# Hybrid SSD, LRU and mixture-of-experts stream step with embedding gate

A Trainium2 kernel in raw Bass, and a series of changes to it. Each change is traced through the code, then its result is given.

The kernel runs one layer step over 384 tokens, 256 of a prompt and eight streams of 16: normalisation, an SSD branch, an LRU branch, a mixing projection, routed experts and a gated embedding at the end. Each engine has its own program, and semaphores alone order them; many semaphores start above zero through the `sem_inc` lines at the top of the vector program. In the SSD part, four groups of four head-pair blocks load a state into an `h0` buffer, transpose it on the tensor engine, update it on the vector engine and store it from the Pool queue. The expert part loops over `n_pass` passes, and the vector engine counts its combine steps in `comb_done`, nine per pass. The last part walks `units`, with slabs loaded by `load_ple`, gated on the scalar engine and added into `x_res` on the vector engine.

## The inputs

The reference program's inputs, by name, type and shape:

~~~text
x_prompt: float32 [1, 256, 2048]
x_sample: float32 [8, 16, 2048]
state_ssm: float32 [1, 8, 32, 64, 128]
state_ssm_conv: float32 [1, 8, 3, 3072]
state_lru: float32 [1, 8, 2048]
state_lru_conv: float32 [1, 8, 3, 2048]
p_prompt: float32 [1, 1, 256, 256]
p_sample: float32 [1, 8, 16, 256]
g_mix: float32 [1, 2048]
w_in: float32 [1, 2048, 13344]
conv_m_w: float32 [1, 4, 3072]
conv_m_b: float32 [1, 3072]
dt_bias: float32 [1, 32]
a_log: float32 [1, 32]
d_skip: float32 [1, 32]
g_ssm: float32 [1, 2048]
w_out_m: float32 [1, 2048, 2048]
conv_r_w: float32 [1, 4, 2048]
conv_r_b: float32 [1, 2048]
w_lru_a: float32 [1, 16, 128, 128]
b_lru_a: float32 [1, 2048]
w_lru_x: float32 [1, 16, 128, 128]
b_lru_x: float32 [1, 2048]
lru_lambda: float32 [1, 2048]
w_out_r: float32 [1, 2048, 2048]
w_o: float32 [1, 2048, 2048]
g_ffn: float32 [1, 2048]
w_router_group: float32 [1, 2048, 4]
b_router_group: float32 [1, 4]
w_router_expert: float32 [1, 2048, 32]
b_router_expert: float32 [1, 32]
w_exp_gate: float32 [1, 32, 2048, 512]
w_exp_up: float32 [1, 32, 2048, 512]
w_exp_down: float32 [1, 32, 512, 2048]
g_ple: float32 [1, 2048]
w_ple_gate: float32 [1, 2048, 2048]
w_ple: float32 [1, 256, 2048]
g_final: float32 [2048]
~~~

## The kernel

This version passes the check below. Parts that the changes do not touch are left out, as marked.

~~~python
import concourse.bass as bass
from concourse import mybir
from contextlib import ExitStack
PARAM_DMAS, CONSTS = 12, 14
SSD_LINKS, LRU_LINKS = 50, 23
D = 2048
KC = D // 128
SEQ, NSEQ, SLEN = 256, 8, 16
T = SEQ + NSEQ * SLEN
NT = T // 128
HEADS, HP, NST, GROUPS = 32, 64, 128, 4
HPG = HEADS // GROUPS
XBC = D + 2 * GROUPS * NST
TAPS = 4
HIST = TAPS - 1
PADDED = HIST + SEQ + NSEQ * (HIST + SLEN)
CONV = PADDED - HIST
S0 = SEQ + HIST
SPAD = SLEN + HIST
OFF_Z, OFF_X = 0, D
OFF_B, OFF_C = OFF_X + D, OFF_X + D + GROUPS * NST
OFF_DT = OFF_X + XBC
OFF_GY = OFF_DT + HEADS
OFF_XL = OFF_GY + D
OFF_GM = OFF_XL + D
OFF_GR = OFF_GM + D
EG, EPG = 4, 8
NE = EG * EPG
FF = D // 4
FC = FF // 128
SLOTS = 64
PASSES = T // SLOTS
PAIRS = NE // 2
COMB = 3 * NT
PLE = 256
EPS = 1e-6
SLAB = 256
SLABF = KC * SLAB
BIG = 1.0e30
P_GMIX, P_GFFN, P_GPLE, P_GSSM = 0, 16, 32, 48
P_BA, P_BX, P_LAM, P_CB = 64, 80, 96, 112
P_CW = 152
P_CR = P_CW + TAPS * 24
P_ROWS = P_CR + TAPS * 16
NCONV = 40
C_DT, C_CUM, C_DD, C_DDF = 0, 3, 6, 9
def hybrid_stream_step(nc, a, outs, scr):
    fp32, i32, bf16 = mybir.dt.float32, mybir.dt.int32, mybir.dt.bfloat16
    ALU, ACT, AX = mybir.AluOpType, mybir.ActivationFunctionType, mybir.AxisListType
# ... lines 50 to 53 left out
    with ctx:
        arena = ctx.enter_context(nc.sbuf_tensor("arena", [128, 53200], fp32))
        banks = [ctx.enter_context(nc.psum_tensor(f"bank{i}", [128, 512], fp32)) for i in range(8)]
        def sem(name):
            return ctx.enter_context(nc.semaphore(name))
        class Region:
            def __init__(self, start, size):
                self.at, self.end = start, start + size
            def take(self, n, parts=128):
                self.at += n
                assert self.at <= self.end, (self.at, self.end)
                return arena[0:parts, self.at - n:self.at]
        def v3(ap, x):
            return ap.rearrange("p (x y) -> p x y", x=x)
        RING, RA, RY, RH, RT = 0, 6 * SLABF, 6 * SLABF + 6144, 6 * SLABF + 2 * 6144, 6 * SLABF + 3 * 6144
# ... lines 69 to 72 left out
        Y = v3(arena[:, RY:RY + 6144], KC)
        H = v3(arena[:, RH:RH + 6144], KC)
# ... lines 75 to 95 left out
        under = Region(RT + keep.at - RT, 6144)
        raw = [under.take(PADDED) for _ in range(2)]
        acc = [under.take(PADDED) for _ in range(2)]
        rs = Region(3 * SLABF, 3 * SLABF)
        decay = v3(rs.take(HPG * T), HPG)
        growth = v3(rs.take(4 * T), 4)
        xsT = v3(rs.take(4 * T), 4)
        x_dt = v3(rs.take(NT * 512), NT)
        x_dd = v3(rs.take(NT * 512), NT)
        h0 = [v3(r.take(NSEQ * NST), NSEQ) for r in (rs, rs, under, under)]
        x_ddf = rs.take(512)
        hT0 = rs.take(512)
        rh = Region(RH, 6144)
        h0T = v3(rh.take(NSEQ * 128), NSEQ)
        Bseg = v3(rh.take(NSEQ * NST), NSEQ)
        BT, CT = rh.take(T), rh.take(T)
        Btok = v3(rh.take(NT * NST), NT)
        cbm = v3(rh.take(NT * 128), NT)
        pst = v3(rh.take(512), 4)
# ... lines 115 to 119 left out
        lw = v3(slot[2][:, 0:1024], 8)
        rm = Region(3 * SLABF, SLABF)
        sg_m, sg_r, t_m, t_r = ([rm.take(T) for _ in range(2)] for _ in range(4))
        rd = Region(3 * SLABF, SLABF)
        dt4, sel = slot[5][:, 1024:1024 + T], slot[5][:, 1024 + T:1024 + T + HEADS]
        dtT, dA, cumT, ddT, dtmp, dtmp2, rmask = (rd.take(T, 32) for _ in range(7))
        ddfT = rd.take(128, 32)
        dcol = rd.take(8, 32)
        w_dt = v3(slot[5][:, 512:512 + KC * HEADS], KC)
        nrm = [slot[4][:, 0:D], slot[4][:, D:2 * D], arena[:, under.at - D:under.at]]
        squares = slot[5][:, 2048:2048 + D]
        skip_rows = slot[5][:, 1024 + T + HEADS:1024 + T + 2 * HEADS]
        prow = v3(slot[5][:, 0:384], 3)
        consts_ready = sem("consts_ready")
        params_in = sem("params_in")
        setup_in, hist_in, gmix_in = sem("setup_in"), sem("hist_in"), sem("gmix_in")
        n_rc, dt_link = sem("n_rc"), sem("dt_link")
        dt_part, dt_sel, tok_ready = sem("dt_part"), sem("dt_sel"), sem("tok_ready")
        x_loaded = [sem(f"x_loaded{t}") for t in range(NT)]
# ... lines 139 to 143 left out
        dt_tr, cum_stored = sem("dt_tr"), sem("cum_stored")
        slab_loaded = [sem("slab_loaded0"), sem("slab_loaded1")]
        side_loaded = sem("side_loaded")
        proj_done, proj_free = sem("proj_done"), sem("proj_free")
        conv_done, silu_done = sem("conv_done"), sem("silu_done")
        cum_loaded, seg_ready, exp_done = sem("cum_loaded"), sem("seg_ready"), sem("exp_done")
        aux_done, aux_evac, w_ready = sem("aux_done"), sem("aux_evac"), sem("w_ready")
        hT0_done, hT0_evac = sem("hT0_done"), sem("hT0_evac")
        pst_done, pst_evac, pst_stored = sem("pst_done"), sem("pst_evac"), sem("pst_stored")
        h0_loaded, h0_tr, h0T_evac = [sem(f"h0_loaded{j}") for j in range(4)], sem("h0_tr"), sem("h0T_evac")
        y_mm, y_free, y_done, y_act = sem("y_mm"), sem("y_free"), sem("y_done"), sem("y_act")
        st_mm, hn_done, hn_stored = sem("st_mm"), sem("hn_done"), sem("hn_stored")
        dch = sem("dch")
        l_ex = sem("l_ex")
        l_mm, l_sig, l_la, l_at, l_w, l_s, l_done = (sem("l_mm"), sem("l_sig"), sem("l_la"), sem("l_at"),
                                                     sem("l_w"), sem("l_s"), sem("l_done"))
        rs_mm, rs_ms, rs_rt = sem("rs_mm"), sem("rs_ms"), sem("rs_rt")
        mix_mm, mix_sig, mix_done = sem("mix_mm"), sem("mix_sig"), sem("mix_done")
        x_again, wo_mm, wo_done = sem("x_again"), sem("wo_mm"), sem("wo_done")
        tails_T, tails_evac, tails_stored = sem("tails_T"), sem("tails_evac"), sem("tails_stored")
        xn2T = Y
        GATE_AT, UP_AT, DOWN_AT = 2 * SLABF, 4 * SLABF, 0
        ssq = v3(sm[:, 176:176 + 8 * NT], NT)
        rr = Region(RH + 2816, 2560)
        w_r = v3(rr.take(KC * 36), KC)
        rbias = rr.take(36)
        L = v3(rr.take(NT * 36), NT)
        em, c1, oh1, oh2, rankm, em2 = (v3(rr.take(NT * NE), NT) for _ in range(6))
# ... lines 172 to 204 left out
        YCUT = 1280
# ... lines 206 to 232 left out
        def staging(n):
            return nrm[n % 3]
        def cols(w, at):
            return w[0, :, ds(at, SLAB)].rearrange("(k p) c -> p k c", p=128)
        class Chain:
            def __init__(self, eng, s):
                self.eng, self.s, self.base, self.k = eng, s, 0, 0
            def __call__(self, ins):
                self.k += 1
                ins.then_inc(self.s, 1)
                self.eng.wait_ge(self.s, self.base + self.k)
            def loop(self, i, per):
                self.start = self.base + self.k
                self.base, self.k = self.start + i * per, 0
            def end(self, trips, per):
                assert self.k == per, self.k
                self.base, self.k = self.start + trips * per, 0
        def ridx_col(k, t):
            return ridx[:, k * NT + t:k * NT + t + 1]
        def spread(ap, n):
            return ap.unsqueeze(len(ap.shape)).broadcast_to(list(ap.shape) + [n])
        def spread_mid(ap, n):
            return ap.unsqueeze(1).broadcast_to([ap.shape[0], n] + list(ap.shape[1:]))
        def streams(ap):
            return ap[:, SEQ:T].rearrange("p (b t) -> p b t", t=SLEN)
        def pstreams(ap):
            return ap[:, S0:PADDED].rearrange("p (b t) -> p b t", t=SPAD)
# ... lines 260 to 266 left out
        def _(sp):
            sp.wait_ge(consts_ready, 1)
            sp.dma_start(prow[0:16, 0, :], a["g_mix"].rearrange("o (c p) -> (o c) p", p=128)).then_inc(gmix_in, 16)
            for t in range(NT):
                src = a["x_prompt"][0, t * 128:(t + 1) * 128, :] if t < 2 else a["x_sample"].rearrange("b s d -> (b s) d")
                sp.dma_start(x_in[:, t, :], src).then_inc(x_loaded[t], 16)
            def load_slab(parity, w, at, used, count):
                sp.wait_ge(used, count)
                sp.sem_inc(wait_stop, 1)
                sp.dma_start(slab[parity], cols(w, at)).then_inc(slab_loaded[parity], 16)
            def ssd_loads(g):
                sp.wait_ge(proj_done, 10 * g + 1)
                for n, off in enumerate((OFF_B, OFF_C)):
                    sp.dma_start(slab[2][:, :, n * 128:(n + 1) * 128],
                                 w_in[0, :, ds(g * NST + off, NST)].rearrange("(k p) c -> p k c", p=128)).then_inc(side_loaded, 16)
                load_slab(0, w_in, g * 512 + OFF_X, proj_done, 10 * g + 1)
                load_slab(1, w_in, g * 512 + OFF_X + SLAB, proj_done, 10 * g + 2)
# ... lines 284 to 327 left out
            def load_expert(e, n):
                for i in range(3):
                    sp.wait_ge(e_step, n * 4 + (1, 2, 4)[i])
                    load_part(e, i)
# ... lines 332 to 341 left out
            sp.wait_ge(pass_ready, 1)
            n_pass = sp.value_load(npass_i[0:1, 0:1], min_val=1, max_val=PASSES)
            with sp.Fori(1, n_pass * NE) as n:
                sp.wait_ge(comb_done, (n // NE) * COMB + COMB + 1)
                sp.sem_inc(wait_stop, 1)
                load_expert(n % NE, n)
            sp.wait_ge(e_step, n_pass * (4 * NE) + 2)
            sp.sem_inc(wait_stop, 1)
            def load_ple(i, h):
                sp.dma_start(ple_slab[i % 2][h], cols(a["w_ple_gate"], i * 512 + h * SLAB)).then_inc(pslab[2 * (i % 2) + h], 16)
            load_ple(0, 0)
            sp.dma_start(w_ple_sb, a["w_ple"][0].rearrange("(k p) c -> p k c", p=128)).then_inc(ple_in, 16)
            load_ple(0, 1)
            for h in range(2):
                sp.wait_ge(comb_done, n_pass * COMB + 1 + 3 * (h + 1))
                sp.sem_inc(wait_stop, 1)
                load_ple(1, h)
            sp.wait_ge(comb_done, n_pass * COMB + 1 + COMB)
            sp.sem_inc(wait_stop, 1)
            sp.dma_start(gfin, a["g_final"].partition_broadcast(128)).then_inc(gfin_in, 16)
            for i in range(2, 4):
# ... lines 363 to 370 left out
        def _(pool):
            pool.memset(slot[5][:, 0:384], 0.0).then_inc(consts_ready, 1)
            pool.memset(ident, 0.0).then_inc(consts_ready, 1)
            pool.memset(ones, 1.0).then_inc(consts_ready, 1)
            pool.memset(convmem[:, :, 0:HIST], 0.0).then_inc(consts_ready, 1)
            pool.dma_start(hist_rows[:, 0:XBC], a["state_ssm_conv"][0].rearrange("b k c -> (b k) c")).then_inc(hist_in, 16)
            pool.dma_start(hist_rows[:, XBC:XBC + D], a["state_lru_conv"][0].rearrange("b k c -> (b k) c")).then_inc(hist_in, 16)
            pool.dma_start(sm[:, 0:128], a["state_lru"][0].rearrange("b (c p) -> (b c) p", p=128)).then_inc(hist_in, 16)
            pool.wait_ge(consts_ready, 4)
            pool.affine_select(out=ident, in_=ident, compare_op=ALU.not_equal, fill=1.0, base=0,
# ... lines 381 to 385 left out
            pool.affine_select(out=stream_of, in_=ones[:, 0:NSEQ], compare_op=ALU.is_ge, fill=0.0, base=0,
                               pattern=[[-SLEN, NSEQ]], channel_multiplier=1).then_inc(consts_ready, 1)
            pool.wait_ge(consts_ready, 8)
            pool.affine_select(out=stream_of, in_=stream_of, compare_op=ALU.is_ge, fill=0.0, base=SLEN - 1,
                               pattern=[[SLEN, NSEQ]], channel_multiplier=-1).then_inc(consts_ready, 1)
            pool.affine_select(out=v3(causal[:, 1, :], NSEQ), in_=v3(causal[:, 0, :], NSEQ), compare_op=ALU.is_ge,
                               fill=0.0, base=0, pattern=[[-SLEN, NSEQ], [0, SLEN]], channel_multiplier=1).then_inc(consts_ready, 1)
            pool.memset(rmask, 1.0).then_inc(consts_ready, 1)
            pool.wait_ge(consts_ready, 11)
# ... lines 395 to 398 left out
            pool.dma_start(dcol[:, 0:1], a["dt_bias"].rearrange("o h -> h o")).then_inc(setup_in, 16)
            pool.dma_start(dcol[:, 1:2], a["a_log"].rearrange("o h -> h o")).then_inc(setup_in, 16)
            pool.dma_start(skip_rows, a["d_skip"][0].partition_broadcast(128)).then_inc(setup_in, 16)
            pool.wait_ge(dt_step, 3)
            pool.dma_start(acum_d, cumT).then_inc(cum_stored, 16)
            def load_h0(jj, parity):
                pool.dma_start(h0[parity], a["state_ssm"][0].rearrange("b (c h) p n -> (h p) c b n", h=2)[:, ds(jj, 1)].rearrange("q o b n -> q (o b) n")
                               ).then_inc(h0_loaded[parity], 16)
            pool.wait_ge(dt_tr, 1)
            for j in range(4):
                load_h0(j, j)
            def store_h(jj, parity):
                pool.wait_ge(hn_done, jj + 2)
                pool.dma_start(ssm_s[0].rearrange("b (c h) p n -> (h p) c b n", h=2)[:, ds(jj, 1)].rearrange("q o b n -> q (o b) n"),
                               h0[parity]).then_inc(hn_stored, 16)
                pool.wait_ge(hn_stored, jj * 16 + 16)
            with pool.Fori(0, KC // 4 - 1) as i:
                for j in range(4):
                    store_h(4 * i + j, j)
                    load_h0(4 * i + j + 4, j)
            for j in range(4):
                store_h(KC - 4 + j, j)
            pool.wait_ge(mix_mm, 4 * KC + 2)
            pool.wait_ge(tails_T, 11)
            for t in range(NT):
                src = a["x_prompt"][0, t * 128:(t + 1) * 128, :] if t < 2 else a["x_sample"].rearrange("b s d -> (b s) d")
                pool.dma_start(x_res[:, t, :], src).then_inc(x_again, 16)
            for t in range(NT):
                src = a["p_prompt"][0, 0, t * 128:(t + 1) * 128, :] if t < 2 else a["p_sample"][0].rearrange("b s d -> (b s) d")
                pool.dma_start(p_in[:, t, :], src).then_inc(p_loaded, 16)
            pool.dma_start(w_r[:, :, 0:EG], a["w_router_group"][0].rearrange("(k p) c -> p k c", p=128)).then_inc(router_in, 16)
# ... lines 430 to 433 left out
            pool.tensor_copy(before_b, before).then_inc(bf_ready, 1)
            pool.tensor_copy(ones_b, ones).then_inc(bf_ready, 1)
            pool.iota(ie32, pattern=[[1, NE]], base=0, channel_multiplier=0, allow_small_or_imprecise_dtypes=True).then_inc(consts_ready, 1)
            pool.iota(ir32, pattern=[[-1, NE]], base=100, channel_multiplier=0, allow_small_or_imprecise_dtypes=True).then_inc(consts_ready, 1)
            pool.wait_ge(pass_ready, 1)
            n_pass = pool.value_load(npass_i[0:1, 0:1], min_val=1, max_val=PASSES)
            with pool.Fori(0, n_pass) as p:
# ... lines 441 to 443 left out
                for n in range(2 * NT):
                    if n == 0:
                        pool.wait_ge(comb_done, p * COMB + COMB + 1)
                        pool.sem_inc(wait_stop, 1)
                    pool.indirect_dma_start(out=cg[n], out_offset=None, in_=y_d[:, :],
                                            in_offset=bass.IndirectOffsetOnAxis(ap=ridx_col(n % 2, n // 2), axis=0)).then_inc(comb_in[n], 16)
        @block.scalar
        def _(act):
            A = nc.scalar.activation
# ... lines 453 to 458 left out
            n = 0
            def rows(src, at, count):
                done = 0
                while done < count:
# ... lines 463 to 471 left out
            def square_tile(n, src, to):
                A(to, src, ACT.Square, accum_out=sm[:, ss_c + n:ss_c + n + 1]).then_inc(n_sq, 1)
                act.wait_ge(n_ms, n + 1)
                A(sm[:, rt_c + n:rt_c + n + 1], sm[:, ms_c + n:ms_c + n + 1], ACT.Sqrt).then_inc(n_rt, 1)
            for name, at in (("g_ffn", P_GFFN), ("g_ple", P_GPLE), ("g_ssm", P_GSSM),
                             ("b_lru_a", P_BA), ("b_lru_x", P_BX), ("lru_lambda", P_LAM)):
# ... lines 478 to 488 left out
            act.wait_ge(n_rc, NT)
            A(staging(2), x_in[:, 2, :], ACT.Identity, scale=sm[:, rstd_c + 2:rstd_c + 3]).then_inc(n_scaled, 1)
            act.wait_ge(consts_ready, CONSTS)
            def to_padded(n, nconv, m):
                act.wait_ge(proj_done, n + 3)
                act.wait_ge(conv_done, nconv + 1)
                bank, r = banks[m % 2], raw[m % 2]
                A(r[:, HIST:S0], bank[:, 0:SEQ], ACT.Copy)
                A(pstreams(r)[:, :, HIST:SPAD], streams(bank[:, 0:T]), ACT.Copy).then_inc(proj_free, 1)
            def history():
                for b in range(2):
                    act.wait_ge(hist_T, b + 1)
                    A(convmem[:, 20 * b:20 * b + 20, HIST:27], v3(banks[6 + b][:, 0:480], 20), ACT.Copy).then_inc(hist_evac, 1)
                act.wait_ge(hist_T, 3)
                A(lru_h0, v3(banks[3][:, 0:128], NSEQ), ACT.Copy).then_inc(hist_evac, 1)
            def time_steps():
                act.wait_ge(setup_in, 16 * 3)
# ... lines 506 to 513 left out
                act.wait_ge(dt_step, 6)
                A(sm[:, lam_s + 16:lam_s + 32], sm[:, lam_s:lam_s + 16], ACT.Exp).then_inc(dt_act, 1)
                act.wait_ge(dt_step, 7)
                A(sm[:, lam_s + 48:lam_s + 64], sm[:, lam_s + 32:lam_s + 48], ACT.Ln).then_inc(dt_act, 1)
            def ssd_group(g):
                first = isinstance(g, int)
                conv_out = [BT, CT] + [xsT[:, j, :] for j in range(4)]
                def silu(m):
                    act.wait_ge(conv_done, 6 * g + m + 3)
                    c = acc[m % 2]
                    A(conv_out[m][:, 0:SEQ], c[:, 0:SEQ], ACT.Silu)
                    A(streams(conv_out[m]), pstreams(c)[:, :, 0:SLEN], ACT.Silu).then_inc(silu_done, 1)
                act.wait_ge(y_done, 4 * g + 1)
                for m in range(6):
                    to_padded(10 * g + m, 6 * g + m, m)
                    if first and m == 0:
                        history()
                    if m:
                        silu(m - 1)
                    if first and m == 2:
                        time_steps()
                silu(5)
                for m in range(6, 10):
                    act.wait_ge(proj_done, 10 * g + m + 3)
                    A(Y[:, 4 * g + m - 6, :], banks[m % 2][:, 0:T], ACT.Silu).then_inc(proj_free, 1)
                    if m == 7:
                        act.wait_ge(seg_ready, g + 1)
                        A(decay, decay, ACT.Exp)
                        A(growth, growth, ACT.Exp).then_inc(exp_done, 1)
                act.wait_ge(hT0_done, g + 1)
                A(hT0, banks[7][:, :], ACT.Copy).then_inc(hT0_evac, 1)
                act.wait_ge(pst_done, g + 1)
                act.wait_ge(pst_stored, 16 * g + 1)
                A(pst, v3(banks[3][:, :], 4), ACT.Copy).then_inc(pst_evac, 1)
                act.wait_ge(pst_evac, g + 1)
                act.dma_start(ssm_p[0, 0].rearrange("(c h) p n -> (h p) c n", h=2)[:, ds(4 * g, 4), :], pst).then_inc(pst_stored, 16)
                for j in range(4):
                    act.wait_ge(h0_tr, 4 * g + j + 1)
                    act.wait_ge(y_mm, 4 * g + j + 1)
                    A(h0T[:, 0:4, :], v3(banks[2][:, :], 4), ACT.Copy)
                    A(h0T[:, 4:8, :], v3(banks[3][:, :], 4), ACT.Copy).then_inc(h0T_evac, 1)
                    act.wait_ge(y_done, 4 * g + j + 2)
                    A(ysq[j % 2], ytmp[j % 2], ACT.Square)
                    A(Y[:, 4 * g + j, :], ytmp[j % 2], ACT.Identity, scale=pcol[:, ds(4 * g + j + P_GSSM, 1)]).then_inc(y_act, 1)
# ... lines 558 to 560 left out
            with act.Fori(0, GROUPS) as g:
# ... lines 562 to 575 left out
                act.wait_ge(l_w, g + 1)
                A(la_, lt, ACT.Sqrt, scale=-1.0).then_inc(l_s, 1)
            act.wait_ge(rs_ms, 1)
            A(rstdB, rstdB, ACT.Sqrt).then_inc(rs_rt, 1)
            act.wait_ge(l_done, GROUPS + 1)
            with act.Fori(0, 8) as i:
# ... lines 582 to 589 left out
            act.wait_ge(tails_T, 11)
            A(sm[0:16, 0:128], banks[4][0:16, 0:128], ACT.Copy).then_inc(tails_evac, 1)
            A(lru_rows, banks[4][:, 128:256], ACT.Copy).then_inc(tails_evac, 1)
            act.wait_ge(tails_evac, 12)
# ... lines 594 to 596 left out
            act.dma_start(lconv_s[0].rearrange("b k c -> (b k) c"), tail_rows[3:27, XBC:XBC + D]).then_inc(tails_stored, 16)
            act.dma_start(lru_p[0, 0].rearrange("(c p) -> c p", p=128), sm[0:16, 0:128]).then_inc(tails_stored, 16)
            act.dma_start(lru_s[0].rearrange("b (c p) -> (b c) p", p=128), lru_rows).then_inc(tails_stored, 16)
            def x_columns(b):
# ... lines 601 to 615 left out
            act.wait_ge(x_ms, 1)
            A(rcol[:, 20, :], rcol[:, 19, :], ACT.Sqrt).then_inc(x_rt, 1)
            act.wait_ge(r_mm, 1)
            A(lgT, banks[7][0:36, 0:T], ACT.Copy).then_inc(lg_out, 1)
# ... lines 620 to 630 left out
            with act.Fori(0, n_pass) as p:
                act.wait_ge(comb_done, p * COMB + COMB + 1)
                with act.Fori(0, PAIRS) as q:
                    for x in range(2):
                        E = p * NE + 2 * q + x
# ... lines 636 to 657 left out
                    act.wait_ge(q_sq, t)
                A(xsq, x_res[:, t, :], ACT.Square, accum_out=q_ss[:, t:t + 1]).then_inc(q_sq, 1)
            act.wait_ge(q_mean, 1)
            A(q_rt, q_ms, ACT.Sqrt).then_inc(q_root, 1)
            act.wait_ge(q_ok, 1)
            act.wait_ge(q_sq, NT)
            for u, (i, t, h) in enumerate(units):
                act.wait_ge(ple_mm, u + 1)
                A(gsig[u % 2], banks[4 + u % 4][:, 0:SLAB], ACT.Sigmoid, scale=q_rstd[:, t:t + 1]).then_inc(ple_sig, 1)
                if (i, h) == (3, 1):
                    A(sm[:, 60 + t:61 + t], ones[:, 0:1], ACT.Sqrt)
                act.wait_ge(ple_done, u + 1)
                if u:
                    act.wait_ge(f_sq, u)
                at = i * 512 + h * SLAB
                A(xsq[:, 0:SLAB], x_res[:, t, at:at + SLAB], ACT.Square, accum_out=f_ss[:, t, 2 * i + h:2 * i + h + 1]).then_inc(f_sq, 1)
                if (i, h) == (3, 1):
                    act.wait_ge(f_ms, t + 1)
                    A(f_root[:, t:t + 1], f_mean[:, t:t + 1], ACT.Sqrt).then_inc(f_rt, 1)
                    act.wait_ge(f_rc, t + 1)
                    A(yfin[t][:, YCUT:D], yfin[t][:, YCUT:D], ACT.Identity, scale=f_rstd[:, t:t + 1]).then_inc(y_scaled, 1)
# ... lines 679 to 683 left out
            act.wait_ge(pst_stored, 16 * GROUPS + 1)
            act.wait_ge(hn_stored, 16 * KC)
        @block.vector
        def _(dve):
            V = nc.vector
            link = Chain(dve, dch)
            TT, TS, STT = V.tensor_tensor, V.tensor_scalar, V.scalar_tensor_tensor
            for started in (y_done, hn_done, l_done, gu_done):
                dve.sem_inc(started, 1)
            dve.sem_inc(comb_done, COMB + 1)
            dve.sem_inc(conv_done, 2)
            dve.sem_inc(n_evac, 4)
            dve.sem_inc(y_free, 1)
            dve.sem_inc(mix_done, 2)
            V.memset(ss_acc, 0.0)
            def norm_stats(n):
                dve.wait_ge(n_sq, n + 1)
                TS(sm[:, ms_c + n:ms_c + n + 1], sm[:, ss_c + n:ss_c + n + 1], 1.0 / D, EPS, ALU.mult, ALU.add).then_inc(n_ms, 1)
                dve.wait_ge(n_rt, n + 1)
                V.reciprocal(sm[:, rstd_c + n:rstd_c + n + 1], sm[:, rt_c + n:rt_c + n + 1]).then_inc(n_rc, 1)
            def norm_scale(n, src, to):
                dve.wait_ge(n_rc, n + 1)
                TS(to, src, sm[:, rstd_c + n:rstd_c + n + 1], None, ALU.mult).then_inc(n_scaled, 1)
            def norm_evict(n, gain, dst, t):
                for b in range(4):
                    dve.wait_ge(n_tr, 4 * n + b + 1)
                    TT(dst[:, 4 * b:4 * b + 4, t * 128:(t + 1) * 128], v3(banks[b][:, :], 4),
                       spread(pcol[:, gain + 4 * b:gain + 4 * b + 4], 128), ALU.mult).then_inc(n_evac, 1)
# ... lines 712 to 714 left out
            dlink(TT(sel, sel, ident[:, 64:96], ALU.add))
            TT(sel, sel, ident[:, 96:128], ALU.add).then_inc(dt_sel, 1)
            dve.wait_ge(ptr_done, 1)
            dlink(V.tensor_copy(pcol[:, 0:16], banks[6][:, 0:16]))
# ... lines 719 to 787 left out
            def ssd_group(g):
                link.base, link.k = ssd_at + g * SSD_LINKS, 0
                for m in range(6):
                    c = (g + 16, g + 20, 4 * g, 4 * g + 1, 4 * g + 2, 4 * g + 3)[m]
                    conv(10 * g + m, 6 * g + m, m, c, lambda k: pcol[:, ds(c + (P_CW + 24 * k), 1)], None)
                    if m == 1 and isinstance(g, int):
                        dve.wait_ge(dt_part, 1)
                        V.tensor_copy(dt4, banks[4][:, 0:T]).then_inc(dt_sel, 1)
                        time_steps()
                    if m == 4 and isinstance(g, int):
                        dve.wait_ge(dt_tr, 1)
                        V.tensor_copy(tokcol, v3(banks[5][:, 0:320], 10)).then_inc(tok_ready, 1)
                dve.wait_ge(tok_ready, 1)
                dve.wait_ge(cum_loaded, 48 * g + 48)
                for t in range(NT):
                    d = decay[:, :, t * 128:(t + 1) * 128]
                    op = TT(d, d, spread(tokcol[:, C_CUM + t, ds(g * HPG, HPG)], 128), ALU.subtract)
                    op = link(op)
                TS(decay, decay, 0.0, None, ALU.min).then_inc(seg_ready, 1)
                dve.wait_ge(aux_done, 5 * g + 1)
                TT(cbm[:, 0:2, :], v3(banks[2][:, 0:256], 2), spread_mid(causal[:, 0, :], 2), ALU.mult)
                link(TT(cbm[:, 2, :], banks[2][:, 256:384], causal[:, 1, :], ALU.mult))
                dve.wait_ge(aux_done, 5 * g + 2)
                link(V.tensor_copy(Btok, v3(banks[3][:, 0:384], 3)))
                link(TT(Bseg, spread_mid(Btok[:, 2, :], NSEQ), spread(stream_of, NST), ALU.mult))
                for t in range(NT):
                    dve.wait_ge(aux_done, 5 * g + 3 + t)
                    bank = v3(banks[4 + t][:, :], HPG)
                    kinds = [(x_dt[:, t, :], C_DT + t), (x_dd[:, t, :], C_DD + t)] + [(x_ddf, C_DDF)] * (t == 0)
                    for dst, col in kinds:
                        last = TT(v3(dst, HPG), bank, spread(tokcol[:, col, ds(g * HPG, HPG)], HP), ALU.mult)
                    last.then_inc(aux_evac, 1)
                dve.wait_ge(exp_done, g + 1)
                for t in range(NT):
                    d = decay[:, :, t * 128:(t + 1) * 128]
                    last = TT(d, d, spread_mid(cbm[:, t, :], HPG), ALU.mult)
                last.then_inc(w_ready, 1)
                for j in range(4):
                    yt, gr = ytmp[j % 2], growth[:, j, :]
                    dve.wait_ge(y_mm, 4 * g + j + 2)
                    link(V.tensor_copy(dec, gr[:, SEQ + SLEN - 1:T:SLEN]))
                    link(TT(gr[:, 128:T], gr[:, 128:T], banks[4][:, 128:T], ALU.mult))
                    op = STT(yt, xsT[:, j, :], dskip[:, ds(4 * g + j, 1)], banks[5][:, 0:T], ALU.mult, ALU.add)
                    op.then_inc(y_free, 1)
                    dve.wait_ge(y_free, 4 * g + j + 2)
                    link(TT(yt[:, 128:T], yt[:, 128:T], gr[:, 128:T], ALU.add))
                    TT(yt, yt, Y[:, 4 * g + j, :], ALU.mult).then_inc(y_done, 1)
                    hb = h0[j]
                    dve.wait_ge(st_mm, 4 * g + j + 1)
                    link(TT(hb, hb, spread(dec, NST), ALU.mult))
                    TT(hb[:, 0:4, :], hb[:, 0:4, :], v3(banks[6][:, :], 4), ALU.add)
                    TT(hb[:, 4:8, :], hb[:, 4:8, :], v3(banks[7][:, :], 4), ALU.add).then_inc(hn_done, 1)
                    dve.wait_ge(y_act, 4 * g + j + 1)
                    link(TT(ss_acc, ss_acc, ysq[j % 2], ALU.add))
                assert link.k == SSD_LINKS, link.k
            dve.wait_ge(hist_evac, 3)
            ssd_group(0)
# ... lines 845 to 896 left out
            for b in range(8):
                for t in range(NT):
                    dve.wait_ge(wo_mm, 3 * b + t + 4)
                    xr = x_res[:, t, b * SLAB:(b + 1) * SLAB]
                    TT(xr, xr, banks[t][:, 0:SLAB], ALU.add).then_inc(wo_done, 1)
            R = lambda c: rcol[:, c, :]
            dve.wait_ge(x_sq, 8 * NT)
# ... lines 904 to 926 left out
            def first_of(oh, vals, top, cand):
                link(TT(oh, vals, spread(top, NE), ALU.is_equal))
                link(TT(oh, oh, spread_mid(ir32, NT), ALU.mult))
                link(V.tensor_reduce(cand, oh, AX.X, ALU.max))
                link(TT(oh, oh, spread(cand, NE), ALU.is_equal))
# ... lines 932 to 937 left out
            def next_pick(q):
                for t in range(NT):
                    last = TT(pick[:, t, :].rearrange("p (e s) -> p e s", s=SLOTS),
                              spread(rankm[:, t, ds(q * 2, 2)] if not isinstance(q, int) else rankm[:, t, 2 * q:2 * q + 2], SLOTS),
                              spread_mid(iota64, 2), ALU.is_equal)
                last.then_inc(pick_ready, 1)
            def xe_columns(n, b):
                dve.wait_ge(xe_tr, n * 4 + b + 2)
                TT(xe[:, 4 * b:4 * b + 4, :], v3(banks[4 + b % 2][:, :], 4),
                   spread(gffn_p[:, 4 * b:4 * b + 4], 128), ALU.mult).then_inc(xe_evac, 1)
# ... lines 948 to 981 left out
            with dve.Fori(0, n_pass) as p:
# ... lines 983 to 992 left out
                def expert_pair(q):
                    next_pick((q + 1) % PAIRS)
                    for x in range(2):
                        E = p * NE + 2 * q + x
# ... lines 997 to 1003 left out
                    for b in range(4):
                        xe_columns(p * PAIRS + q + 1, b)
                dve.sem_inc(wait_stop, 1)
                with dve.Fori(0, PAIRS - 1) as q:
                    expert_pair(q)
                dve.wait_ge(pick_ready, p * PAIRS + PAIRS)
                dve.sem_inc(wait_stop, 1)
                mlink(TS(rankm, rankm, float(SLOTS), None, ALU.subtract))
                dve.sem_inc(wait_stop, 1)
                expert_pair(PAIRS - 1)
                for n in range(2 * NT):
                    k, t = n % 2, n // 2
                    dve.wait_ge(comb_in[n], p * 16 + 16)
                    for lo, hi in ((0, D),) if k == 0 else ((0, D // 2), (D // 2, D)):
                        STT(x_res[:, t, lo:hi], cg[n][:, lo:hi], pweight[:, k, t:t + 1], x_res[:, t, lo:hi],
                            ALU.mult, ALU.add).then_inc(comb_done, 1)
                    dve.wait_ge(comb_done, p * COMB + COMB + 1 + 3 * t + (3 if k else 1))
                mlink.end(1, 13)
            dve.wait_ge(q_sq, NT)
# ... lines 1023 to 1026 left out
            for u, (i, t, h) in enumerate(units):
# ... lines 1028 to 1033 left out
                xr = x_res[:, t, at:at + SLAB]
                TT(gsig[u % 2], gsig[u % 2], banks[4 + u % 4][:, SLAB:2 * SLAB], ALU.mult).then_inc(ple_step, 1)
                dve.wait_ge(ple_step, u + 1)
                TT(xr, xr, gsig[u % 2], ALU.add).then_inc(ple_done, 1)
                if i == 3:
                    dve.wait_ge(ple_done, u + 1)
                    flink(TT(yfin[t][:, at:at + SLAB], xr, gfin[:, at:at + SLAB], ALU.mult))
                if (i, h) == (3, 1):
# ... lines 1042 to 1049 left out
        def _(pe):
# ... lines 1051 to 1058 left out
            pe.wait_ge(gmix_in, 16)
            tr(banks[6][:, 0:16], prow[0:16, 0, :], ident[0:16, 0:16]).then_inc(ptr_done, 1)
            def norm_T(n, src):
                pe.wait_ge(n_scaled, n + 1)
                for b in range(4):
                    pe.wait_ge(n_evac, 4 * n + b + 1)
                    for q in range(4):
                        last = tr(banks[b][:, 128 * q:128 * q + 128], src[:, (4 * b + q) * 128:(4 * b + q + 1) * 128], ident)
                    last.then_inc(n_tr, 1)
            for t in range(NT):
                norm_T(t, staging(t))
            def history_and_params():
                pe.wait_ge(hist_in, 16 * 3)
                for b in range(2):
                    for c in range(20):
                        last = tr(banks[6 + b][:, 24 * c:24 * c + 24], hist_rows[:, (20 * b + c) * 128:(20 * b + c + 1) * 128], ident[0:24, 0:24])
                    last.then_inc(hist_T, 1)
                tr(banks[3][:, 0:128], sm[:, 0:128], ident).then_inc(hist_T, 1)
                pe.wait_ge(params_in, 16 * PARAM_DMAS)
                for b in range(3):
                    last = tr(banks[2][:, 128 * b:128 * b + 128], prow[:, b, :], ident)
                last.then_inc(ptr_done, 1)
            def dt_partial():
                pe.wait_ge(dt_loaded, 16)
                for k in range(KC // 4):
                    for j in range(4):
                        last = mm(banks[4][32 * j:32 * j + HEADS, 0:T], w_dt[:, 4 * k + j, :], xnT[:, 4 * k + j, :],
                                  start=(k == 0), stop=(k == KC // 4 - 1))
                last.then_inc(dt_part, 1)
            def dt_sum():
                pe.wait_ge(dt_sel, 2)
                mm(banks[5][0:HEADS, 0:T], sel, dt4, start=True, stop=True).then_inc(dt_done, 1)
            def dt_columns():
                pe.wait_ge(dt_step, 5)
                for n, (src, t) in enumerate([(dtT, 0), (dtT, 1), (dtT, 2), (cumT, 0), (cumT, 1), (cumT, 2),
                                              (ddT, 0), (ddT, 1), (ddT, 2), (ddfT, 0)]):
                    last = tr(banks[5][:, 32 * n:32 * n + 32], src[:, t * 128:(t + 1) * 128], ident[0:32, 0:32])
                last.then_inc(dt_tr, 1)
            def ssd_group(g):
# ... lines 1098 to 1134 left out
                pe.wait_ge(aux_evac, 3 * g + 3)
                mm(banks[7][:, :], Btok[:, 0, :], x_dd[:, 0, :], start=True, stop=True).then_inc(hT0_done, 1)
                for j in range(4):
                    mm(banks[3][:, j * 128:(j + 1) * 128], x_ddf[:, j * 128:(j + 1) * 128], Btok[:, 0, :], start=True, stop=False)
                    last = mm(banks[3][:, j * 128:(j + 1) * 128], x_dd[:, 1, j * 128:(j + 1) * 128], Btok[:, 1, :], start=False, stop=True)
                last.then_inc(pst_done, 1)
                pe.wait_ge(w_ready, g + 1)
                pe.wait_ge(hT0_evac, g + 1)
                pe.wait_ge(pst_evac, g + 1)
                for j in range(4):
                    pe.wait_ge(h0_loaded[j], 16 * g + 16)
                    for b in range(NSEQ):
                        last = tr(banks[2 + b // 4][:, (b % 4) * 128:(b % 4 + 1) * 128], h0[j][:, b, :], ident)
                    last.then_inc(h0_tr, 1)
                    pe.wait_ge(y_free, 4 * g + j + 1)
                    for t in range(NT):
                        for h in range(2):
                            mm(banks[5][h * 64:h * 64 + 64, t * 128:(t + 1) * 128],
                               x_dt[:, t, j * 128 + h * 64:j * 128 + h * 64 + 64],
                               decay[:, 2 * j + h, t * 128:(t + 1) * 128], start=True, stop=True)
                    mm(banks[4][:, 128:256], hT0[:, j * 128:(j + 1) * 128], CT[:, 128:256], start=True, stop=True)
                    pe.wait_ge(h0T_evac, 4 * g + j + 1)
                    for b in range(NSEQ):
                        s = slice(SEQ + b * SLEN, SEQ + (b + 1) * SLEN)
                        last = mm(banks[4][:, s], h0T[:, b, :], CT[:, s], start=True, stop=True)
                    last.then_inc(y_mm, 1)
                    pe.wait_ge(hn_done, 4 * g + j + 1)
                    for half in range(2):
                        rows = slice(64 * half, 64 * half + 64)
                        last = mm(banks[6 + half][:, :], x_dd[rows, 2, j * 128:(j + 1) * 128], Bseg[rows, 4 * half:4 * half + 4, :],
                                  start=True, stop=True)
                    last.then_inc(st_mm, 1)
            ssd_group(0)
            with pe.Fori(1, GROUPS) as g:
                ssd_group(g)
            with pe.Fori(0, GROUPS) as g:
                for s in range(4):
                    pe.wait_ge(slab_loaded[s % 2], 32 * g + (s // 2) * 16 + 128 + 16)
                    for c in range(2):
# ... lines 1174 to 1180 left out
                pe.wait_ge(conv_done, 4 * g + 24 + 4 + 2)
                pe.wait_ge(h0T_evac, KC)
                pe.wait_ge(hn_done, KC + 1)
                for m in range(4):
                    pe.wait_ge(l_sig, 4 * g + m + 1)
                    b = 2 + 2 * (m % 2)
                    mm(banks[b][:, 0:T], lw[:, m, :], xl[:, m, :], start=True, stop=True)
                    mm(banks[b + 1][:, 0:T], lw[:, 4 + m, :], xl[:, m, :], start=True, stop=True).then_inc(l_mm, 1)
            mm(banks[6][:, 0:T], ones, ss_acc, start=True, stop=True).then_inc(rs_mm, 1)
            pe.wait_ge(proj_free, 72 + 2)
            with pe.Fori(0, 8) as i:
# ... lines 1192 to 1213 left out
            tr(banks[4][0:16, 0:128], lru_end[:, 0, :], ident)
            tr(banks[4][:, 128:256], lru_end[:, 1:9, :], ident).then_inc(tails_T, 1)
            pe.wait_ge(mix_done, KC + 2)
            pe.wait_ge(tails_evac, 12)
# ... lines 1218 to 1226 left out
            def logits(b):
                for k in (2 * b, 2 * b + 1):
                    pe.wait_ge(xT_evac, k + 1)
                    last = mm(banks[7][0:36, 0:T], w_r[:, k, :], xn2T[:, k, :], start=(k == 0), stop=(k == KC - 1))
                return last
# ... lines 1232 to 1281 left out
            with pe.Fori(0, n_pass) as p:
                with pe.Fori(0, PAIRS) as q:
                    for x in range(2):
                        E = p * NE + 2 * q + x
# ... lines 1286 to 1310 left out
            def tile_transposes(t):
                for half in range(2):
                    pe.wait_ge(comb_done, n_pass * COMB + 3 * t + 3 + half)
                    pe.sem_inc(wait_stop, 1)
                    for b in (2 * half, 2 * half + 1):
                        if t:
# ... lines 1317 to 1322 left out
            for u, (i, t, h) in enumerate(units):
                bank, w = banks[4 + u % 4], ple_slab[i % 2][h]
                pe.wait_ge(pslab[2 * (i % 2) + h], 16 * (i // 2) + 16)
                pe.wait_ge(xp_evac, 4 * t + 4)
                if u >= 4:
                    pe.wait_ge(ple_done, u - 3)
                for k in range(KC):
                    mm(bank[:, 0:SLAB], xn2T[:, k, t * 128:(t + 1) * 128], w[:, k, :], start=(k == 0), stop=(k == KC - 1))
# ... lines 1331 to 1338 left out
_INS = ['x_prompt', 'x_sample', 'state_ssm', 'state_ssm_conv', 'state_lru', 'state_lru_conv', 'p_prompt', 'p_sample',
# ... lines 1340 to 1343 left out
_OUTS = [(1, SEQ, D), (NSEQ, SLEN, D),
         (1, 1, HEADS, HP, NST), (1, 1, HIST, XBC), (1, 1, D), (1, 1, HIST, D),
         (1, NSEQ, HEADS, HP, NST), (1, NSEQ, HIST, XBC), (1, NSEQ, D), (1, NSEQ, HIST, D)]
def kernel(**inputs):
# ... lines 1348 to 1354 left out
    for name in _INS:
        x = _np.ascontiguousarray(inputs[name])
        arrays[f"in_{name}_dram"] = x
        ins[name] = nc.dram_tensor(f"in_{name}_dram", x.shape, _mybir.dt.from_np(x.dtype), kind="ExternalInput").ap()
    outs = [nc.dram_tensor(f"out_{i}_dram", s, f32, kind="ExternalOutput").ap() for i, s in enumerate(_OUTS)]
    scratch = [nc.dram_tensor(n, s, f32).ap() for n, s in
# ... lines 1361 to 1365 left out
~~~

## The check

Each version is built for the chip and then run in the instruction-level simulator with its race detector on. The run must end, and the outputs must be finite and agree with the reference within bounds. A version can fail by a data race (a PSUM bank conflict among them), a semaphore race, a deadlock, NaN or inf, wrong values, a read of memory that it has not written, or a refusal by the build. The simulator fills memory that was never written with NaN and refuses most reads of bytes that still belong to an earlier tile.

## Change 1, to the kernel above

~~~diff
--- before.py
+++ after.py
@@ -102,7 +102,7 @@
         xsT = v3(rs.take(4 * T), 4)
         x_dt = v3(rs.take(NT * 512), NT)
         x_dd = v3(rs.take(NT * 512), NT)
-        h0 = [v3(r.take(NSEQ * NST), NSEQ) for r in (rs, rs, under, under)]
+        h0 = [v3(rs.take(NSEQ * NST), NSEQ) for _ in range(2)]
         x_ddf = rs.take(512)
         hT0 = rs.take(512)
         rh = Region(RH, 6144)
@@ -126,7 +126,7 @@
         ddfT = rd.take(128, 32)
         dcol = rd.take(8, 32)
         w_dt = v3(slot[5][:, 512:512 + KC * HEADS], KC)
-        nrm = [slot[4][:, 0:D], slot[4][:, D:2 * D], arena[:, under.at - D:under.at]]
+        nrm = [slot[4][:, 0:D], slot[4][:, D:2 * D], arena[:, under.at:under.at + D]]
         squares = slot[5][:, 2048:2048 + D]
         skip_rows = slot[5][:, 1024 + T + HEADS:1024 + T + 2 * HEADS]
         prow = v3(slot[5][:, 0:384], 3)
@@ -150,7 +150,7 @@
         aux_done, aux_evac, w_ready = sem("aux_done"), sem("aux_evac"), sem("w_ready")
         hT0_done, hT0_evac = sem("hT0_done"), sem("hT0_evac")
         pst_done, pst_evac, pst_stored = sem("pst_done"), sem("pst_evac"), sem("pst_stored")
-        h0_loaded, h0_tr, h0T_evac = [sem(f"h0_loaded{j}") for j in range(4)], sem("h0_tr"), sem("h0T_evac")
+        h0_loaded, h0_tr, h0T_evac = [sem("h0_loaded0"), sem("h0_loaded1")], sem("h0_tr"), sem("h0T_evac")
         y_mm, y_free, y_done, y_act = sem("y_mm"), sem("y_free"), sem("y_done"), sem("y_act")
         st_mm, hn_done, hn_stored = sem("st_mm"), sem("hn_done"), sem("hn_stored")
         dch = sem("dch")
@@ -348,7 +348,7 @@
             sp.wait_ge(e_step, n_pass * (4 * NE) + 2)
             sp.sem_inc(wait_stop, 1)
             def load_ple(i, h):
-                sp.dma_start(ple_slab[i % 2][h], cols(a["w_ple_gate"], i * 512 + h * SLAB)).then_inc(pslab[2 * (i % 2) + h], 16)
+                sp.dma_start(ple_slab[i % 2][h], cols(a["w_ple_gate"], i * 512 + h * SLAB)).then_inc(pslab[h], 16)
             load_ple(0, 0)
             sp.dma_start(w_ple_sb, a["w_ple"][0].rearrange("(k p) c -> p k c", p=128)).then_inc(ple_in, 16)
             load_ple(0, 1)
@@ -405,19 +405,19 @@
                 pool.dma_start(h0[parity], a["state_ssm"][0].rearrange("b (c h) p n -> (h p) c b n", h=2)[:, ds(jj, 1)].rearrange("q o b n -> q (o b) n")
                                ).then_inc(h0_loaded[parity], 16)
             pool.wait_ge(dt_tr, 1)
-            for j in range(4):
+            for j in range(2):
                 load_h0(j, j)
             def store_h(jj, parity):
                 pool.wait_ge(hn_done, jj + 2)
                 pool.dma_start(ssm_s[0].rearrange("b (c h) p n -> (h p) c b n", h=2)[:, ds(jj, 1)].rearrange("q o b n -> q (o b) n"),
                                h0[parity]).then_inc(hn_stored, 16)
                 pool.wait_ge(hn_stored, jj * 16 + 16)
-            with pool.Fori(0, KC // 4 - 1) as i:
-                for j in range(4):
-                    store_h(4 * i + j, j)
-                    load_h0(4 * i + j + 4, j)
-            for j in range(4):
-                store_h(KC - 4 + j, j)
+            with pool.Fori(0, KC // 2 - 1) as i:
+                for j in range(2):
+                    store_h(2 * i + j, j)
+                    load_h0(2 * i + j + 2, j)
+            for jj in (KC - 2, KC - 1):
+                store_h(jj, jj % 2)
             pool.wait_ge(mix_mm, 4 * KC + 2)
             pool.wait_ge(tails_T, 11)
             for t in range(NT):
@@ -664,8 +664,6 @@
             for u, (i, t, h) in enumerate(units):
                 act.wait_ge(ple_mm, u + 1)
                 A(gsig[u % 2], banks[4 + u % 4][:, 0:SLAB], ACT.Sigmoid, scale=q_rstd[:, t:t + 1]).then_inc(ple_sig, 1)
-                if (i, h) == (3, 1):
-                    A(sm[:, 60 + t:61 + t], ones[:, 0:1], ACT.Sqrt)
                 act.wait_ge(ple_done, u + 1)
                 if u:
                     act.wait_ge(f_sq, u)
@@ -832,7 +830,7 @@
                     dve.wait_ge(y_free, 4 * g + j + 2)
                     link(TT(yt[:, 128:T], yt[:, 128:T], gr[:, 128:T], ALU.add))
                     TT(yt, yt, Y[:, 4 * g + j, :], ALU.mult).then_inc(y_done, 1)
-                    hb = h0[j]
+                    hb = h0[j % 2]
                     dve.wait_ge(st_mm, 4 * g + j + 1)
                     link(TT(hb, hb, spread(dec, NST), ALU.mult))
                     TT(hb[:, 0:4, :], hb[:, 0:4, :], v3(banks[6][:, :], 4), ALU.add)
@@ -1142,9 +1140,9 @@
                 pe.wait_ge(hT0_evac, g + 1)
                 pe.wait_ge(pst_evac, g + 1)
                 for j in range(4):
-                    pe.wait_ge(h0_loaded[j], 16 * g + 16)
+                    pe.wait_ge(h0_loaded[j % 2], 32 * g + 16 * (j // 2 + 1))
                     for b in range(NSEQ):
-                        last = tr(banks[2 + b // 4][:, (b % 4) * 128:(b % 4 + 1) * 128], h0[j][:, b, :], ident)
+                        last = tr(banks[2 + b // 4][:, (b % 4) * 128:(b % 4 + 1) * 128], h0[j % 2][:, b, :], ident)
                     last.then_inc(h0_tr, 1)
                     pe.wait_ge(y_free, 4 * g + j + 1)
                     for t in range(NT):
@@ -1160,8 +1158,7 @@
                     last.then_inc(y_mm, 1)
                     pe.wait_ge(hn_done, 4 * g + j + 1)
                     for half in range(2):
-                        rows = slice(64 * half, 64 * half + 64)
-                        last = mm(banks[6 + half][:, :], x_dd[rows, 2, j * 128:(j + 1) * 128], Bseg[rows, 4 * half:4 * half + 4, :],
+                        last = mm(banks[6 + half][:, :], x_dd[:, 2, j * 128:(j + 1) * 128], Bseg[:, 4 * half:4 * half + 4, :],
                                   start=True, stop=True)
                     last.then_inc(st_mm, 1)
             ssd_group(0)
~~~

The change keeps two `h0` buffers instead of four, rewrites the slice of `nrm[2]`, contracts the state matmul over all partitions, drops a `Sqrt` activation, and has `load_ple` increment `pslab[h]`. Two things are to be checked: whether each `h0_loaded` wait on the tensor engine matches the load into that buffer, and whether every `pslab` entry waited on before the `ple_slab` matmuls receives the increments its wait demands.

`load_h0(jj, parity)` adds 16 to `h0_loaded[parity]`, and block `jj` goes to parity `jj % 2`, so it is load number `jj // 2 + 1` there. At `jj = 4g + j` the tensor engine waits for `32 * g + 16 * (j // 2 + 1)`, which equals 16 times that number. The next load of the buffer comes behind `hn_done` of block `jj`, so each wait has one meaning.

`load_ple(0, 0)` and `load_ple(1, 0)` both add to `pslab[0]`, to 16 and to 32. Between them SP waits only for `comb_done`, raised by the vector engine's combine of tile 0; nothing asks that the tensor engine has passed its `pslab[0]` wait for 16. Both transfers can be in flight, and the Trainium skill's DMA page states that a later transfer's increments can then fill an earlier one's count. That wait is met by either load: a semaphore race.

`pslab[2]` and `pslab[3]` receive nothing from `load_ple`, so the `i = 1` waits starve too. Starvation shows only once the engines rest; the ambiguous wait comes while loads are still being issued.

Verdict: it fails with a semaphore race.

Result: the version failed with a semaphore race.

~~~text
SemaphoreRace: PE (I-5849) waits for semaphore $227 pslab0 >= 16, which can be met by SP (I-345) (incremented it to 16) and also by SP (I-354) (incremented it to 32): on hardware the wait may pass after either.
~~~

## Change 2, to the kernel above

~~~diff
--- before.py
+++ after.py
@@ -102,7 +102,7 @@
         xsT = v3(rs.take(4 * T), 4)
         x_dt = v3(rs.take(NT * 512), NT)
         x_dd = v3(rs.take(NT * 512), NT)
-        h0 = [v3(r.take(NSEQ * NST), NSEQ) for r in (rs, rs, under, under)]
+        h0 = [v3(rs.take(NSEQ * NST), NSEQ) for _ in range(2)]
         x_ddf = rs.take(512)
         hT0 = rs.take(512)
         rh = Region(RH, 6144)
@@ -126,7 +126,7 @@
         ddfT = rd.take(128, 32)
         dcol = rd.take(8, 32)
         w_dt = v3(slot[5][:, 512:512 + KC * HEADS], KC)
-        nrm = [slot[4][:, 0:D], slot[4][:, D:2 * D], arena[:, under.at - D:under.at]]
+        nrm = [slot[4][:, 0:D], slot[4][:, D:2 * D], arena[:, under.at:under.at + D]]
         squares = slot[5][:, 2048:2048 + D]
         skip_rows = slot[5][:, 1024 + T + HEADS:1024 + T + 2 * HEADS]
         prow = v3(slot[5][:, 0:384], 3)
@@ -150,7 +150,7 @@
         aux_done, aux_evac, w_ready = sem("aux_done"), sem("aux_evac"), sem("w_ready")
         hT0_done, hT0_evac = sem("hT0_done"), sem("hT0_evac")
         pst_done, pst_evac, pst_stored = sem("pst_done"), sem("pst_evac"), sem("pst_stored")
-        h0_loaded, h0_tr, h0T_evac = [sem(f"h0_loaded{j}") for j in range(4)], sem("h0_tr"), sem("h0T_evac")
+        h0_loaded, h0_tr, h0T_evac = [sem("h0_loaded0"), sem("h0_loaded1")], sem("h0_tr"), sem("h0T_evac")
         y_mm, y_free, y_done, y_act = sem("y_mm"), sem("y_free"), sem("y_done"), sem("y_act")
         st_mm, hn_done, hn_stored = sem("st_mm"), sem("hn_done"), sem("hn_stored")
         dch = sem("dch")
@@ -405,19 +405,19 @@
                 pool.dma_start(h0[parity], a["state_ssm"][0].rearrange("b (c h) p n -> (h p) c b n", h=2)[:, ds(jj, 1)].rearrange("q o b n -> q (o b) n")
                                ).then_inc(h0_loaded[parity], 16)
             pool.wait_ge(dt_tr, 1)
-            for j in range(4):
+            for j in range(2):
                 load_h0(j, j)
             def store_h(jj, parity):
                 pool.wait_ge(hn_done, jj + 2)
                 pool.dma_start(ssm_s[0].rearrange("b (c h) p n -> (h p) c b n", h=2)[:, ds(jj, 1)].rearrange("q o b n -> q (o b) n"),
                                h0[parity]).then_inc(hn_stored, 16)
                 pool.wait_ge(hn_stored, jj * 16 + 16)
-            with pool.Fori(0, KC // 4 - 1) as i:
-                for j in range(4):
-                    store_h(4 * i + j, j)
-                    load_h0(4 * i + j + 4, j)
-            for j in range(4):
-                store_h(KC - 4 + j, j)
+            with pool.Fori(0, KC // 2 - 1) as i:
+                for j in range(2):
+                    store_h(2 * i + j, j)
+                    load_h0(2 * i + j + 2, j)
+            for jj in (KC - 2, KC - 1):
+                store_h(jj, jj % 2)
             pool.wait_ge(mix_mm, 4 * KC + 2)
             pool.wait_ge(tails_T, 11)
             for t in range(NT):
@@ -664,8 +664,6 @@
             for u, (i, t, h) in enumerate(units):
                 act.wait_ge(ple_mm, u + 1)
                 A(gsig[u % 2], banks[4 + u % 4][:, 0:SLAB], ACT.Sigmoid, scale=q_rstd[:, t:t + 1]).then_inc(ple_sig, 1)
-                if (i, h) == (3, 1):
-                    A(sm[:, 60 + t:61 + t], ones[:, 0:1], ACT.Sqrt)
                 act.wait_ge(ple_done, u + 1)
                 if u:
                     act.wait_ge(f_sq, u)
@@ -832,7 +830,7 @@
                     dve.wait_ge(y_free, 4 * g + j + 2)
                     link(TT(yt[:, 128:T], yt[:, 128:T], gr[:, 128:T], ALU.add))
                     TT(yt, yt, Y[:, 4 * g + j, :], ALU.mult).then_inc(y_done, 1)
-                    hb = h0[j]
+                    hb = h0[j % 2]
                     dve.wait_ge(st_mm, 4 * g + j + 1)
                     link(TT(hb, hb, spread(dec, NST), ALU.mult))
                     TT(hb[:, 0:4, :], hb[:, 0:4, :], v3(banks[6][:, :], 4), ALU.add)
@@ -1142,9 +1140,9 @@
                 pe.wait_ge(hT0_evac, g + 1)
                 pe.wait_ge(pst_evac, g + 1)
                 for j in range(4):
-                    pe.wait_ge(h0_loaded[j], 16 * g + 16)
+                    pe.wait_ge(h0_loaded[j % 2], 32 * g + 16 * (j // 2 + 1))
                     for b in range(NSEQ):
-                        last = tr(banks[2 + b // 4][:, (b % 4) * 128:(b % 4 + 1) * 128], h0[j][:, b, :], ident)
+                        last = tr(banks[2 + b // 4][:, (b % 4) * 128:(b % 4 + 1) * 128], h0[j % 2][:, b, :], ident)
                     last.then_inc(h0_tr, 1)
                     pe.wait_ge(y_free, 4 * g + j + 1)
                     for t in range(NT):
@@ -1160,8 +1158,7 @@
                     last.then_inc(y_mm, 1)
                     pe.wait_ge(hn_done, 4 * g + j + 1)
                     for half in range(2):
-                        rows = slice(64 * half, 64 * half + 64)
-                        last = mm(banks[6 + half][:, :], x_dd[rows, 2, j * 128:(j + 1) * 128], Bseg[rows, 4 * half:4 * half + 4, :],
+                        last = mm(banks[6 + half][:, :], x_dd[:, 2, j * 128:(j + 1) * 128], Bseg[:, 4 * half:4 * half + 4, :],
                                   start=True, stop=True)
                     last.then_inc(st_mm, 1)
             ssd_group(0)
~~~

The change keeps two `h0` buffers and two `h0_loaded` semaphores instead of four, rewrites the slice of `nrm[2]`, contracts the state matmul over all 128 partitions, and drops a `Sqrt` activation. Two things are to be checked: whether `load_h0` and `store_h` reuse each `h0` buffer only after its readers and writers finish, and whether `Bseg` is zero on the rows outside each half's streams.

`store_h(jj, parity)` waits `hn_done >= jj + 2`; with the starting 1 that means update `jj` is done. The update waits `st_mm`, raised by a matmul behind the block's transposes, and the Trainium skill's TensorE page has matmuls complete in program order, so those reads are over. `pool.wait_ge(hn_stored, jj * 16 + 16)` completes the store before `load_h0` of block `jj + 2` refills the buffer. Two loads plus 7 trips of two make 16; 14 stores plus two make 16, matching `16 * KC`. The tensor engine's count, `32 * g + 16 * (j // 2 + 1)`, is 16 for each load into that buffer up to block `4g + j`.

`stream_of` keeps a one only where `16b <= p <= 16b + 15`. Streams 0 to 3 are therefore zero on rows 64 to 127, streams 4 to 7 on rows 0 to 63, and `Bseg` is `Btok[:, 2, :]` times that. The rows added to each half are rows of `x_dd[:, 2, :]` and `Btok[:, 2, :]` that the other half's matmul already used in the kernel above, so they are finite and contribute zero.

Two `take` calls of 1024 columns leave `under`, so `under.at` falls by `D` and `nrm[2]` names the same columns. The dropped `Sqrt` carries no `then_inc`, and no printed line after it names its columns of `sm`.

Verdict: it passes the check.

Result: the version passed the check.

## Change 3, to the kernel above

~~~diff
--- before.py
+++ after.py
@@ -1160,8 +1160,7 @@
                     last.then_inc(y_mm, 1)
                     pe.wait_ge(hn_done, 4 * g + j + 1)
                     for half in range(2):
-                        rows = slice(64 * half, 64 * half + 64)
-                        last = mm(banks[6 + half][:, :], x_dd[rows, 2, j * 128:(j + 1) * 128], Bseg[rows, 4 * half:4 * half + 4, :],
+                        last = mm(banks[6 + half][:, :], x_dd[:, 2, j * 128:(j + 1) * 128], Bseg[:, 4 * half:4 * half + 4, :],
                                   start=True, stop=True)
                     last.then_inc(st_mm, 1)
             ssd_group(0)
~~~

The change makes both state matmuls into `banks[6 + half]` contract over all 128 partitions of `x_dd` and `Bseg` instead of the 64 rows of that half. Two things are to be checked: whether `Bseg[:, 4 * half:4 * half + 4, :]` is zero on the rows of the other half, and whether all 128 rows of `x_dd[:, 2, :]` and `Bseg` are written and finite before the matmuls.

`stream_of` starts from ones; the first `affine_select` keeps `p - 16b >= 0` and the second keeps `15 + 16b - p >= 0`. Column `b` is therefore one on rows `16b` to `16b + 15` and zero elsewhere. `Bseg` is `Btok[:, 2, :]` times it. Slice 0:4 is zero on rows 64 to 127, and slice 4:8 is zero on rows 0 to 63, so the extra 64 rows of each contraction add `x_dd` times zero.

One `TT` writes `Bseg` over all 128 rows and eight streams, and `link` waits for it. The loop over `t` then writes `x_dd[:, t, :]` from a whole bank; at `t = 2` that write is `last` and carries the third `aux_evac` of the group. The tensor engine passes `pe.wait_ge(aux_evac, 3 * g + 3)` before its `j` loop, so every row is in place. The 64-row matmuls of the kernel above between them consume rows 0 to 127 of `x_dd[:, 2, :]` and of `Btok[:, 2, :]` through `Bseg`, so both are finite there. The output is still 512 columns, one bank, behind the same `hn_done` wait.

Verdict: it passes the check.

Result: the version passed the check.
